# A change to a kernel

A Trainium2 kernel in Tile. Each change is traced through the code before it is run; then its result is given, and at the end why.

## The inputs

From the reference program:

~~~python
D_MODEL = 1024
BATCH = 1
SEQ = 128
DEPTH = 1
DEC_BATCH = 1
DEC_SEQ = 1024
PAST_LEN = 256
GRID_W = 64
MIX_W = D_MODEL
FOURIER_W = D_MODEL // 4
FOURIER_HEADS = 4
FOURIER_DH = FOURIER_W // FOURIER_HEADS
MLSTM_W = 3 * D_MODEL // 8
MLSTM_HEADS = 4
MLSTM_DH = MLSTM_W // MLSTM_HEADS
S5_W = MIX_W - FOURIER_W - MLSTM_W
S5_GROUP_CH = 16
S5_GROUPS = S5_W // S5_GROUP_CH
S5_STATE = 64
N_GATES = 2 * 2 * MLSTM_HEADS
P_IN = FOURIER_W + 3 * MLSTM_W + N_GATES + MLSTM_W + S5_W
D_FF = -(-8 * D_MODEL // (3 * 256)) * 256
CHUNK = 128
EPS = 1e-6
kernel_name = "hybrid_fnet_mlstm_s5_prefix_dit_step"
F32 = jnp.float32
~~~

The reference program's inputs, by name, type and shape:

~~~text
x_prompt: float32 [1, 128, 1024]
x_sample: float32 [1, 1024, 1024]
state_mlstm_C: float32 [1, 1, 2, 4, 96, 96]
state_mlstm_n: float32 [1, 1, 2, 4, 96]
state_mlstm_m: float32 [1, 1, 2, 4]
state_s5_re: float32 [1, 1, 2, 24, 64]
state_s5_im: float32 [1, 1, 2, 24, 64]
c: float32 [1, 1024]
c_ctx: float32 [1024]
w_ada: float32 [1, 1024, 6144]
b_ada: float32 [1, 6144]
norm1_w: float32 [1, 1024]
norm2_w: float32 [1, 1024]
w_in: float32 [1, 1024, 2192]
b_gates: float32 [1, 16]
w_fourier: float32 [1, 256, 256]
mlstm_norm_w: float32 [1, 384]
s5_lambda_re: float32 [1, 2, 24, 64]
s5_lambda_im: float32 [1, 2, 24, 64]
s5_log_step: float32 [1, 2, 24]
s5_b_re: float32 [1, 24, 64, 16]
s5_b_im: float32 [1, 24, 64, 16]
s5_c_re: float32 [1, 24, 16, 64]
s5_c_im: float32 [1, 24, 16, 64]
s5_d: float32 [1, 24, 16]
w_glu: float32 [1, 384, 768]
w_out: float32 [1, 1024, 1024]
w_gate: float32 [1, 1024, 2816]
w_up: float32 [1, 1024, 2816]
w_down: float32 [1, 2816, 1024]
norm_f: float32 [1024]
~~~

## The kernel

This version passes the check below. Parts that the changes do not touch are left out, as marked.

~~~python
from bisect import bisect_left
from collections import defaultdict
from contextlib import ExitStack
import numpy as np
import concourse.bass as bass
import concourse.tile as tile
from concourse import mybir
from concourse._compat import with_exitstack
F32 = mybir.dt.float32
F32R = mybir.dt.float32r
BF16 = mybir.dt.bfloat16
AF = mybir.ActivationFunctionType
# ... lines 13 to 16 left out
D = 1024
NT = 9
NTOK = 1152
NB = 3
BL = 384
H = 4
DH = 96
G = 24
HG = 2
NS = G // HG
NP = 146
# ... lines 28 to 74 left out
class Pool:
    def __init__(self, w, pool, bufs):
        self.w, self.pool, self.bufs, self.hist, self.kept = w, pool, bufs, defaultdict(list), {}
    def place(self, shape, dt, name, bufs=None):
        self.kept[name] = self.tile(shape, dt, name, bufs=bufs)
    def tile(self, shape, dt, name, tag=None, bufs=None):
        if (tag or name) in self.kept:
            return self.kept.pop(tag or name)
        n = self.bufs if bufs is None else bufs
        t = self.pool.tile(shape, dt, name=name, tag=tag or name, bufs=n)
        h = self.hist[tag or name]
        h.append(t.tensor.name)
        if len(h) > n:
            self.w.free[h[-1]] = self.w.last.get(h[-1 - n], 0.0)
        return t
class Weaver:
# ... lines 91 to 94 left out
        self.done, self.streams, self.order = set(), {}, {}
        self.banks, self.idle = banks, {i: 0.0 for i in range(8)}
        self.held, self.fed = {}, {}
# ... lines 98 to 105 left out
    def slot(self, busy, t, cost):
# ... lines 107 to 109 left out
        first, begin = i, min(t, busy[i][0]) if i < len(busy) else t
# ... lines 111 to 132 left out
    def has(self, *names):
        return lambda: all(n in self.done for n in names)
    def bank(self, *shapes, keep=0):
        yield lambda: len(self.idle) >= len(shapes) + keep
        out = []
        for sh in shapes:
            i = min(self.idle, key=self.idle.get)
            t = self.banks.tile(sh, F32, name=f"bank{i}", tag=f"bank{i}", bufs=1)
            self.free[t.tensor.name] = self.idle.pop(i)
            self.held[t.tensor.name] = i
            out.append(t)
        return out
    def give(self, *tiles):
        for t in tiles:
            n = t.tensor.name
            self.idle[self.held.pop(n)] = self.last.get(n, 0.0)
    def add(self, name, gen, prio):
        self.streams[name] = [gen, None]
        self.order[name] = prio
# ... lines 152 to 167 left out
    def run(self, *until):
        while not all(n in self.done for n in until):
            best = None
            for name in sorted(self.streams, key=self.order.get):
                h = self.head(name)
                if isinstance(h, Either):
                    h = [min(h, key=lambda s: self.start(s) + s.cost)]
                if h is not None:
                    t = self.start(h[0] if isinstance(h, list) else h)
                    if best is None or t < best[0] - 1.0:
                        best = (t, name, h)
            if best is None:
                if any(self.head(n) is not None for n in list(self.streams)) or all(n in self.done for n in until):
                    continue
                raise RuntimeError(f"streams are stuck: {list(self.streams)}")
            for s in best[2] if isinstance(best[2], list) else [best[2]]:
                self.emit(s)
            self.streams[best[1]][1] = None
@with_exitstack
def tile_trunk(ctx, tc, I, O, dbg=None):
# ... lines 188 to 190 left out
    V, S, P_, T, Q = (Engine(k, e) for k, e in zip("VSPTQ", (nc.vector, nc.scalar, nc.gpsimd, nc.tensor, nc.sync)))
    VP = object()
    wv = Weaver(ctx.enter_context(tc.tile_pool(name="pp", bufs=1, space=PSUM)))
    has, bank, give, add, run, done = wv.has, wv.bank, wv.give, wv.add, wv.run, wv.done
    def show(name, ap):
        if dbg is not None and name in dbg:
            t = nc.dram_tensor("dbg_" + name, tuple(ap.shape), F32, kind="ExternalOutput").ap()
            nc.sync.dma_start(t, ap if ap.dtype == F32 else ap.bitcast(F32))
    def pool(stack, name, bufs=1, side=None):
        return Pool(wv, stack.enter_context(tc.tile_pool(name=name, bufs=bufs, side=side, reuse_waits="tile")), bufs)
    const = pool(ctx, "const")
    small = pool(ctx, "small", 2)
    dram = ctx.enter_context(tc.tile_pool(name="dram", bufs=1, space=DRAM))
    def mm3(out, lh, ll, rh, rl, first, last, upon=False):
        return [T.matmul(out, lh, rl, start=first, stop=False, skip_group_check=upon),
                T.matmul(out, ll, rh, start=False, stop=False, skip_group_check=upon),
                T.matmul(out, lh, rh, start=False, stop=last, skip_group_check=upon)]
    def tt(e, out, a, b, op):
        if e is VP:
            return Either(tt(x, out, a, b, op) for x in (V, P_))
        return e.tensor_tensor(out=out, in0=a, in1=b, op=op)
# ... lines 212 to 216 left out
        return V.scalar_tensor_tensor(out=out, in0=a, scalar=s, in1=b, op0=op0, op1=op1)
    def act(out, a, f, **k):
        return S.activation(out=out, in_=a, func=f, **k)
# ... lines 220 to 222 left out
    def feed(name, items, make, depth):
        f = wv.fed[name] = [[], 0]
        def stream():
            for n, it in enumerate(items):
                yield lambda n=n: n - f[1] < (depth(n) if callable(depth) else depth)
                t = yield from make(it)
                f[0].append(t)
        return stream()
    def take(name):
        f = wv.fed[name]
        yield lambda: len(f[0]) > 0
        return f[0].pop(0)
    def used(name):
        wv.fed[name][1] += 1
# ... lines 237 to 240 left out
        yield lambda n=f[2]: n - f[1] < depth
# ... lines 242 to 251 left out
    def rstd_of(ss, n, width, tag, bufs=None):
# ... lines 253 to 263 left out
    def cst(name, shape, src=None, pl=const, eng=P_):
# ... lines 265 to 273 left out
        return dram.tile(shape, F32, name=n)
# ... lines 275 to 280 left out
    x1_d = scratch("x1_d", [NT, 128, D])
    nit_d = scratch("nit_d", [2, NT, H, 128])
    g_d = scratch("g_d", [2, 2, D])
# ... lines 284 to 303 left out
    AB = [const.tile([128, 4, 2, 2], F32, name=f"AB{i}") for i in range(4)]
    ADA = [(0, 2, 1, 3), (4, 5, 6, 8, 7, 9, 10, 11)]
    def ada_loads(part, raw_of, depth):
        def load(it):
            j, k0 = it
            raw = yield from raw_of()
# ... lines 310 to 361 left out
    def norm_turn(pl):
        cur = []
        def make(it):
            b, k = it
            if k == 0:
                cur[:] = yield from take("xs")
            ps, = yield from bank([128, BL], keep=1)
            yield [T.transpose(ps[:, i * 128:(i + 1) * 128], cur[i][:, k * 128:(k + 1) * 128], ident) for i in range(3)]
            if k == 7:
                for i in range(3):
                    used("x")
            if k % 4 == 0:
                yield has(f"affine0{k // 4}")
            t = pl.tile([128, BL], F32, name="xt", tag="xt", bufs=3)
            ab = AB[k // 4]
            for a, e, st in ([(0, BL, 0)] if b < 2 else [(0, 256, 0), (256, BL, 1)]):
                yield act(t[:, a:e], ps[:, a:e], AF.Identity, scale=ab[:, k % 4, 0, st:st + 1], bias=ab[:, k % 4, 1, st:st + 1])
            give(ps)
            return t
# ... lines 381 to 391 left out
    def load_x(t, c):
        return Q.dma_start(t, I["x_sample"][c * 128:(c + 1) * 128] if c < 8 else I["x_prompt"])
    def norm_first(pl):
        def make(c):
            yield has(("wa24", "wa12", "wa14")[c] if c < 3 else "adafeed")
            x = pl.tile([128, D], F32, name="x", tag="x", bufs=XS)
            yield load_x(x, c)
            return x
        add("xfeed", feed("x", range(NT), make, XS), 4)
        ss = pl.tile([128, NT], F32, name="ss")
        def scale(b):
            xt = []
            for i in range(3):
                x = yield from take("x")
                sq = pl.tile([128, D], BF16, name="sq", bufs=1)
# ... lines 407 to 450 left out
    def wfeed_make(n):
        yield has("wa32")
        raw = wp.tile([128, 8, 128], F32, name="wraw", bufs=2)
        yield Q.dma_start(raw, I["w_feat"][n])
        i = next(wturn) % 2
        hi = wp.tile([128, 8, 128], F32R, name=f"whi{i}")
        lo = wp.tile([128, 8, 128], F32R, name=f"wlo{i}")
        yield from split(raw, hi, lo, P_)
        return hi, lo
    def project(kinds, batch=1):
        tiles = [(kd, g) for kd in kinds for g in range(KINDS[kd][1])]
        for t0 in range(0, len(tiles), batch):
            cur = tiles[t0:t0 + batch]
            ws, sts = [], []
            for b in range(NB):
                yield has(f"x{b}")
                for n, (kd, g) in enumerate(cur):
                    if b == 0:
                        ws.append((yield from take("wfeat")))
                        sts.append(wp.tile([128, 8 * NP], F32, name="st", bufs=2))
                    hi, lo = ws[n]
# ... lines 472 to 477 left out
    def project_out(kinds):
        for _ in range(NB * sum(KINDS[kd][1] for kd in kinds)):
            kd, g, b, st, ps = yield from take("pev")
# ... lines 481 to 496 left out
    def s5_small(pl):
# ... lines 498 to 524 left out
        lr, li, st = sm("lr"), sm("li"), sm("stp")
# ... lines 526 to 534 left out
        yield act(lam8, x, AF.Exp, scale=8.0)
# ... lines 536 to 545 left out
        cs, sn = sm("cs"), sm("sn")
# ... lines 547 to 551 left out
        for i in range(4):
            pr, pi_, pn = sm(f"pwr{i}"), sm(f"pwi{i}"), sm(f"pwn{i}")
# ... lines 554 to 561 left out
        sq = [(cs, sn)]
# ... lines 563 to 577 left out
        yield V.reciprocal(out=den, in_=den)
# ... lines 579 to 626 left out
    def s5_out(pl):
        cw, dd = L5["cw"], L5["dd"]
        for s in range(NS):
# ... lines 630 to 638 left out
            wo = pl.tile([128, 2, HG, 128], F32, name="wo", bufs=2)
# ... lines 640 to 681 left out
    def s5_run(pl, par, x0, fin):
# ... lines 683 to 688 left out
        for pr in range(par, G // 2, 2):
# ... lines 690 to 696 left out
            pS = yield from bank([128, 2, NP], [128, 2, NP], keep=2)
# ... lines 698 to 738 left out
            wo, tm = L5["out", pr]
# ... lines 740 to 766 left out
    avec = ml.tile([128, 2, NT, H], F32, name="avec")
# ... lines 768 to 773 left out
    def vg_feed(pl):
        def make(k0):
            raw = pl.tile([128, 2, 400], F32, name="vraw", bufs=2)
            yield Q.dma_start(raw, I["w_vg"][:, k0:k0 + 2])
            hi = pl.tile([128, 2, 400], F32R, name=f"vhi{k0}")
            lo = pl.tile([128, 2, 400], F32R, name=f"vlo{k0}")
            yield from split(raw, hi, lo, VP)
            return hi, lo
        return feed("vg", range(0, 8, 2), make, 4)
    def vg_project(pl):
        ws = []
# ... lines 785 to 787 left out
        for c in range(NT):
# ... lines 789 to 791 left out
            for k in range(8):
                if c == 0 and k % 2 == 0:
                    ws.append((yield from take("vg")))
                hi, lo = ws[k // 2]
# ... lines 796 to 804 left out
    def mlstm_prep(mp_):
# ... lines 806 to 828 left out
        yield act(e, e, AF.Exp, scale=-1.0)
        yield act(e, e, AF.Ln, bias=1.0)
        yield tt(V, lf, lf, e, ALU.subtract)
        for t in range(2):
            src = [lf[:, :, d, :] if t == 0 else g4[:, :, d, 0, :] for d in range(2)]
# ... lines 834 to 849 left out
        yield V.tensor_tensor_scan(out=bS, data0=one, data1=L[:, 0], initial=0.0, op0=ALU.mult, op1=ALU.add)
        yield V.tensor_tensor_scan(out=mL, data0=L[:, 0], data1=L[:, 1], initial=-3.0e38, op0=ALU.add, op1=ALU.max)
# ... lines 852 to 866 left out
        yield act(it, nm, AF.Exp, bias=mpc)
        fl = L[:, 0]
        yield act(fl, mS, AF.Exp, scale=-1.0)
        for d in range(2):
            yield Q.dma_start(O[4][0, 0, d, :].unsqueeze(1), mS[32 + 64 * d:36 + 64 * d, 127:128])
        pn, = yield from bank([128, 2, 100], keep=1)
        for t, src in ((0, nm), (1, it)):
# ... lines 874 to 889 left out
        for t, (u, src) in enumerate(((mL, fl), (bS, it))):
# ... lines 891 to 907 left out
            return raws.tile([128, 1024], F32, name="fraw").rearrange("p (k j) -> p k j", k=2)
# ... lines 909 to 924 left out
    for n, shape, k in (("wo", [128, 2, HG, 128], 2), ("tm", [128, HG, 128], 2), ("R", [16, HG, 15, 16], 1), ("wi", [128, HG, 2, 128], 2),
                        ("bp0", [128, HG, 8, 16], 1), ("bp1", [128, HG, 8, 16], 1), ("fo", [128, 2, G], 1), ("cf0", [128, G], 1), ("cf1", [128, G], 1)):
# ... lines 927 to 937 left out
        return raws.tile([128, 1024], F32, name="fraw").rearrange("p (k j) -> p k j", k=2)
# ... lines 939 to 953 left out
    def glu_weights(gp, yp):
        def make(k):
            raw = yp.tile([128, 768], F32, name="wgr")
            yield Q.dma_start(raw, I["w_glu"][:, k])
            w = [gp.tile([128, 768], F32R, name=f"wg{i}{k}") for i in range(2)]
            yield from split(raw, w[0], w[1], P_)
            return w
        return feed("gluw", range(3), make, 3)
    def glu_load(gp):
        def make(k):
            yield has(*[f"y{p}" for p in range(4 * k, 4 * k + 4)])
            yT = gp.tile([128, 8, 144], F32, name="yT", bufs=2)
            yield Q.dma_start(yT, y_d[8 * k:8 * k + 8].rearrange("g c t n -> (g c) t n"))
            return yT
        return feed("yT", range(3), make, 2)
    def glu_feed(gp):
        def make(k):
            yT = yield from take("yT")
            yield has(f"xfree{k}")
            y = [unit("t", k, i, "y", (8, 144)) for i in range(2)]
            yield from split(yT, y[0], y[1], V)
            used("yT")
            return (yield from take("gluw")), y
        return feed("glu", range(3), make, 3)
    def glu(gp):
        wy = []
        for b in range(NB):
            ns = slice(48 * b, 48 * b + 48)
            for i in range(3):
                pg = yield from bank([128, 8, 48], [128, 8, 48])
                sg_ = gp.tile([128, 8, 48], F32, name="sgl", bufs=2)
                so = gp.tile([128, 48, 8], F32, name="so", bufs=2)
                for j in (1, 0):
                    cs = slice(384 * j + 128 * i, 384 * j + 128 * i + 128)
# ... lines 988 to 1008 left out
    def kv_feed(pl):
        def make(c):
            yield has("k0", "k1", "k2")
            kc = yield from load_heads(pl, k_d, c, "skc", 2)
            va = yield from load_va(pl, c, "sva", 2)
            return kc, va
        return feed("kc", order, make, 2)
    def kv_weight(pl):
        def make(c):
            kc, va = yield from take("kc")
            yield has("prep")
            pk, = yield from bank([128, H, 96], keep=2)
            yield [T.transpose(pk[:, h], kc[:, h], ident[:96, :96]) for h in range(H)]
            kt = pl.tile([128, H, 96], F32, name="kt", bufs=3)
            yield act(kt, pk, AF.Copy)
            give(pk)
            wvv = pl.tile([128, H, 2, 97], F32, name="wv", bufs=2)
            for d in range(2):
                yield tt(V if d else P_, wvv[:, :, d], va, wvec[:, d, c].unsqueeze(2).to_broadcast([128, H, 97]), ALU.mult)
            used("kc")
            return kt, wvv
        return feed("kw", order, make, 2)
    def mlstm_states(pl):
# ... lines 1032 to 1035 left out
        def decayed(d, c):
            dc = pl.tile([96, H, 97], F32, name="dc", bufs=2)
            g = gcol(d, c)
            yield tt(P_, dc, Cst[d][:, c], ends[:96, 1, g:g + 4].unsqueeze(2).to_broadcast([96, H, 97]), ALU.mult)
            return dc
        hp = [slice(0, 2), slice(2, 4)]
        for c in order:
            kt, wvv = yield from take("kw")
            pkv = yield from bank([96, 2, 2, 97], [96, 2, 2, 97], keep=1)
# ... lines 1045 to 1048 left out
            used("kw")
            if c == 8:
                for d in range(2):
# ... lines 1052 to 1054 left out
                    yield P_.dma_start(O[2][0, 0, d].rearrange("h k e -> k h e"), cn[:, :, 0:96])
                    yield P_.dma_start(O[3][0, 0, d].rearrange("h k -> k h"), cn[:, :, 96])
# ... lines 1057 to 1067 left out
    def fourier(fp):
        fc = {n: fp.tile([128, 128], F32, name=n) for n in ("cch", "sch", "crw", "srw", "nsrw", "ccl", "nscl", "cpr", "nspr")}
        wf = fp.tile([128, 2, 256], F32, name="wf")
        for n in ("cch", "sch"):
            yield Q.dma_start(fc[n], I[n])
        yield Q.dma_start(wf, I["w_four"])
        for n in ("crw", "srw", "nsrw", "ccl", "nscl", "cpr", "nspr"):
            yield Q.dma_start(fc[n], I[n])
        mcs = fp.tile([128, 2, 512], F32, name="mcs")
        for kt in range(2):
            pm, = yield from bank([128, 512], keep=1)
# ... lines 1079 to 1086 left out
        add("zfeed", feed("z", range(9), zload, 3), 20)
        def to_ab(_):
            z = yield from take("z")
            pa, = yield from bank([128, 512], keep=1)
            for kt in range(2):
                yield T.matmul(pa, z[:, kt], mcs[:, kt], start=kt == 0, stop=kt == 1)
            used("z")
# ... lines 1094 to 1097 left out
        add("ab", feed("ab", range(9), to_ab, 2), 29)
        for cl in range(8):
            ab = yield from take("ab")
            pv, = yield from bank([128, 512], keep=1)
# ... lines 1102 to 1105 left out
            used("ab")
# ... lines 1107 to 1117 left out
        yield has("vstore", "ab")
        add("vfeed", feed("v", range(8), vload, 4), 20)
        for b in range(NB):
            yield lambda b=b: len(MF) > b
            po = yield from bank([128, BL], [128, BL], keep=1)
            for i in range(3):
                c = 3 * b + i
                if c < 8:
                    t, cm, sm2 = (yield from take("v")), fc["ccl"], fc["nscl"]
                else:
                    t, cm, sm2 = (yield from take("ab")), fc["cpr"], fc["nspr"]
                for ft in range(2):
                    o = po[ft][:, i * 128:(i + 1) * 128]
                    yield [T.matmul(o, t[:, ft * 128:ft * 128 + 128], cm, start=True, stop=False),
                           T.matmul(o, t[:, 256 + ft * 128:256 + ft * 128 + 128], sm2, start=False, stop=True)]
                if c < 8:
                    used("v")
            for ft in range(2):
                yield from split(po[ft], MF[b][0][:, ft], MF[b][1][:, ft], V)
            give(*po)
            done.add(f"mf{b}")
    VS = 2
    def v_store(fp):
        wv.fed["pv"] = [[], 0]
        for _ in range(8):
            cl, pv = yield from take("pv")
# ... lines 1144 to 1147 left out
    MF = []
    sg = ctx.enter_context(ExitStack())
    gp = pool(sg, "glu")
    with ExitStack() as sy:
# ... lines 1152 to 1157 left out
        run("proj", "ada")
# ... lines 1159 to 1163 left out
        add("vstore", v_store(four), 28)
        add("fourier", fourier(four), 30)
        run("prep", "glufeed")
# ... lines 1167 to 1170 left out
    run("glu", "states")
    sg.close()
    MT = [[unit("t", b, i, "mt", (3, BL)) for i in range(2)] for b in range(NB)]
    front = []
    def mlstm_front(pl):
        nxt = {}
        def loads(c):
            nxt[c] = ((yield from load_heads(pl, q_d, c, "qc", 3)), (yield from load_heads(pl, k_d, c, "kc", 2)),
                      (yield from load_va(pl, c, "va", 3)))
        def nload(c, d):
            nb = pl.tile([128, H, 128], F32, name="nb", bufs=2)
            yield Q.dma_start(nb, nit_d[d, c if d == 0 or c == 8 else 7 - c].unsqueeze(0).to_broadcast([128, H, 128]))
            nxt[c, d] = nb
        yield from loads(0)
        yield from nload(0, 0)
        for c in range(NT):
            if c > 1:
                yield has(f"pn{c - 2}")
            if c + 1 < NT:
                yield from loads(c + 1)
            qc, kc, va = nxt.pop(c)
            out = []
            pS, = yield from bank([128, H, 128], keep=1)
            for h in range(H):
                yield T.matmul(pS[:, h], kc[:, h], qc[:, h], start=True, stop=True)
            for d in range(2):
                if d == 0:
                    yield from nload(c, 1)
# ... lines 1199 to 1210 stand in the diff
            add(f"back{c}", mlstm_back(pl, c), c)
    def mlstm_back(pl, c):
        b, i = divmod(c, 3)
        cs = slice(i * 128, (i + 1) * 128)
        if c > 1:
            yield has(f"m{c - 2}")
# ... lines 1217 to 1249 stand in the diff
        hf = hh.rearrange("p h e -> p (h e)")
        yield [T.transpose(pt[:, j], hf[:, j * 128:(j + 1) * 128], ident) for j in range(3)]
        mt = pl.tile([128, 3, 128], F32, name=f"mt{c % 2}")
        yield tt(V, mt, pt, og, ALU.mult)
        give(pt)
# ... lines 1255 to 1356 stand in the diff
        for i, c in enumerate(cs):
            yield ts(V, x1[c], x1[c], r[:, i:i + 1], ALU.mult)
    def affined(cs, k, t):
        ps, = yield from bank([128, len(cs), 128], keep=1)
        yield [T.transpose(ps[:, i], x1[c][:, k * 128:(k + 1) * 128], ident) for i, c in enumerate(cs)]
        yield has(f"affine1{k // 4}")
        ab, st = AB[2 + k // 4], int(cs[0] == 8)
        yield act(t, ps, AF.Identity, scale=ab[:, k % 4, 0, st:st + 1], bias=ab[:, k % 4, 1, st:st + 1])
        give(ps)
    def norm_h0():
        yield has(*[f"x1_{c}" for c in range(4)])
        yield from scaled(range(4))
        for k in range(8):
            if k % 4 == 0:
                yield has(f"ob{k // 4}")
                Y["12"[k // 4] + "1"] = [unit("f", k // 4, n, "y2", (4, 512)) for n in range(2)]
            t = xw.tile([128, 512], F32, name="xt", bufs=4)
            yield from affined(range(4), k, t)
            hi, lo = Y["12"[k // 4] + "1"]
            yield from split(t, hi[:, k % 4], lo[:, k % 4], V)
        for _ in range(4):
            used("x1")
    def norm_h1():
# ... lines 1380 to 1385 left out
        def unit_of(i, name):
            yield has(f"wo{i}")
            return wo_unit(i, name).rearrange("p (k t) -> p k t", k=4)
        def new(q, *at):
            us = []
            for n, i in enumerate(at):
                us.append((yield from unit_of(i, f"{q}{n}")))
# ... lines 1393 to 1395 left out
        for k in KS:
            b12.append(xw.tile([128, 512], F32, name="xt", bufs=4))
# ... lines 1398 to 1406 left out
        for k in KS:
            yield from affined(range(4, 8), k + 4, b22[:, k])
            if k == 0:
                yield has("obf")
                Y["22"] = [unit("f", 2, n, "y2", (4, 512)) for n in range(2)]
            yield from split(b22[:, k], *[u[:, k] for u in Y["22"]], VP)
        for _ in range(4):
            used("x1")
# ... lines 1415 to 1426 left out
        yield from new("T4", 7, 2)
        for k in KS:
            d, e = (xw.tile([128, 512], F32, name=n, bufs=b) for n, b in (("xd", 2), ("xt", 4)))
            yield tt(VP, d, f("21", k)[0], f("T2", k)[0], ALU.subtract)
            yield tt(VP, e, f("21", k)[1], f("T2", k)[1], ALU.subtract)
            yield tt(VP, d, d, e, ALU.add)
            yield from split(d, *part["T4"][k], VP)
        done.add("T4")
    def norm_p():
        yield has("x1_8", "norm_h0")
        yield from scaled([8])
        YP.extend(unit("t", 0, n, "yp", (8, 128)) for n in range(2))
        for k0 in range(0, 8, 2):
            t = xw.tile([128, 2, 128], F32, name="xtp")
            for k in range(2):
# ... lines 1442 to 1448 stand in the diff
    h_d = [scratch(f"h_d{g}", [7, b - a, 128, 512]) for g, (a, b) in enumerate(GROUPS)]
    hp_d = [scratch(f"hp_d{g}", [3, b - a, 128, 128]) for g, (a, b) in enumerate(GROUPS)]
    for n in ("r0", "r1", "S"):
        wv.fed[n] = [[], 0, 0]
    def weights1():
        def cut(h, raw):
            yield from room(f"r{h}", 1)
            yield has(f"ob{1 + h}")
            rs = [unit("t", 1 + h, n, "r", (4, 2, 128)) for n in range(2)]
            yield from split(raw, *rs, VP)
            push(f"r{h}", rs)
        def fraw():
            t = yield from take("fraw")
            return t.rearrange("p (k d j) -> p k d j", k=4, d=2)
        def part(h):
            raw = yield from fraw()
            yield from cut(h, raw)
            return raw
        def psplit(src):
            yield from room("S", 2)
            s = [fa.tile([128, 4, 128], F32R, name=f"s{n}", bufs=2) for n in "hl"]
            yield from split(src, *s, VP)
            push("S", s)
        for n in range(2 * NG):
            w0 = yield from part(0)
            if n < 2:
                used("fraw")
                w1 = yield from part(1)
                used("fraw")
                continue
            w1 = yield from fraw()
# ... lines 1480 to 1487 left out
            used("fraw")
            yield tt(VP, w1[:, :, 0], w1[:, :, 0], d, ALU.subtract)
            yield from psplit(w1[:, :, 0])
            used("fraw")
    def prod(ps, w, q):
        for k in range(4):
            yield mm3(ps, w[0][:, k], w[1][:, k], Y[q][0][:, k], Y[q][1][:, k], k == 0, k == 3)
    def prompt(bp, h, r):
        yield has("norm_p")
        for k in range(4):
            yield mm3(bp, YP[0][:, 4 * h + k], YP[1][:, 4 * h + k], r[0][:, k], r[1][:, k], h == 0 and k == 0, h == 1 and k == 3)
    def prompt_out(i, up, bp, pg, pl):
        hp = pl.tile([128, 2, 128], F32, name=f"hp{up}")
        if not up:
            yield act(hp, bp, AF.Silu)
            pg.append(hp)
# ... lines 1504 to 1507 left out
    def prompt_store(i, hp, pl):
# ... lines 1509 to 1514 left out
        q = P_ if i == NG - 1 else Q
# ... lines 1516 to 1519 left out
    def gate_up():
# ... lines 1521 to 1523 left out
        for i in range(1, NG):
# ... lines 1525 to 1527 left out
    def first_unit():
        gate, val, pg = {}, {}, []
        for up in range(2):
            r0 = yield from take("r0")
            ab = []
            for d in range(2):
# ... lines 1534 to 1537 left out
                if up:
                    t = xw.tile([128, D], F32, name="xr", bufs=5)
                    ab.append((t[:, 0:512], t[:, 512:1024]))
                else:
                    ab.append([L5["fpu"].tile([128, 512], F32, name="pu", bufs=4) for _ in range(2)])
# ... lines 1543 to 1560 left out
            r1 = yield from take("r1")
# ... lines 1562 to 1564 left out
            bp, = yield from bank([128, 2, 128], keep=1)
            yield from prompt(bp, 0, r0)
            used("r0")
# ... lines 1568 to 1570 left out
            used("r1")
            hp = yield from prompt_out(0, up, bp, pg, L5["fpu"])
        pend.append((0, hp, L5["fpu"]))
# ... lines 1574 to 1578 left out
        yield from put("P1", val[0])
# ... lines 1580 to 1584 left out
    def gate_or_up(i, up, sg, pg):
        r = [(yield from take("r0")), None]
        g, n, _ = where[i]
        if up and i == NG - 1:
# ... lines 1589 to 1591 left out
        def spart(ps, q):
            s = yield from take("S")
            yield from prod(ps, s, q)
            used("S")
        def fresh(name, bufs):
            return L5["ffb"].tile([128, 512], F32, name=name, bufs=bufs)
        def store(m, t):
            yield (P_ if i == NG - 1 else Q).dma_start(h_d[g][MS.index(m), n], t)
        def hsum(m, a, b, op, out=None):
            t = L5["ffb"].tile([128, 512], F32, name="hs", bufs=3) if out is None else out
# ... lines 1602 to 1604 left out
        def hidden(q):
            if q != 1:
                yield from store({3: "P4", 0: "P1", 2: "P2"}[q], sg[q])
# ... lines 1608 to 1612 left out
        def result(q, src):
            if not up:
                sg[q] = fresh("sg", 5)
                yield act(sg[q], src, AF.Silu)
            else:
                yield tt(VP, sg[q], src, sg[q], ALU.mult)
# ... lines 1619 to 1624 left out
        if pend:
            yield from prompt_store(*pend.pop())
        bp, = yield from bank([128, 2, 128], keep=1)
        yield from prompt(bp, 0, r[0])
        used("r0")
# ... lines 1630 to 1646 left out
        bc, = yield from bank([128, 512], keep=1)
        r[1] = yield from take("r1")
# ... lines 1649 to 1657 left out
        used("r1")
# ... lines 1659 to 1666 left out
        if up:
            pend.append((i, hp, L5["ffb"]))
            if i == NG - 1:
                yield from prompt_store(*pend.pop())
    def down_start():
        yield has("last_up")
        raw = [L5["ffb"].tile([128, 512], F32, name=f"{n}raw") for n in "hw"]
        yield Q.dma_start(raw[0], h_d[0][0, 0])
        yield Q.dma_start(raw[1], I["w_down"][1, 0, :, 0:512])
        hs, ws = [[L5["ffb"].tile([128, 512], F32R, name=f"{n}{x}") for x in "hl"] for n in "hw"]
        yield from split(raw[0], *hs, VP)
        yield from split(raw[1], *ws, VP)
        early = []
        yield has("gate_up")
        for t in range(4):
            early.extend((yield from bank([128, 512], keep=1)))
            yield mm3(early[t], *[x[:, chunk_slice(t)] for x in hs], *ws, True, False)
        L5["early"] = early
# ... lines 1685 to 1691 stand in the diff
        run("fourier")
# ... lines 1693 to 1699 stand in the diff
    fa = pool(so_, "ffa", side="right")
    done.add("woB")
    xst, xsa = ctx.enter_context(ExitStack()), ctx.enter_context(ExitStack())
    xw = pool(xst, "xw")
    xa = pool(xsa, "xa")
    ss2 = xw.tile([128, NT], F32, name="ss2")
    add("x1evac", evac_x1(), 9)
    add("x1feed", x1_feed(xw), 19)
    add("norm_h0", norm_h0(), 10)
    add("norm_h1", norm_h1(), 11)
    add("norm_p", norm_p(), 12)
    run("woutfeed")
    add("weights1", weights1(), 21)
    add("gate_up", gate_up(), 50)
    run("out", "x1evac")
    xsa.close()
    L5["fpu"] = pool(so_, "fpu", side="right")
    done.add("fpu")
    run("norm_h1", "norm_p", "unit0")
# ... lines 1719 to 1722 left out
    run("gate_up", "down_start")
# ... lines 1724 to 1730 left out
    acc = [acc_p.tile([128, D], F32, name=f"acc{c}") for c in range(NT)]
    fin_ = pool(dst, "fin")
    nf = fin_.tile([128, D], F32, name="nf")
    g2bc, g2p = (fin_.tile([128, D], F32, name=n) for n in ("g2bc", "g2p"))
    sqd = fin_.tile([128, 512], BF16, name="sqd")
    cols = [slice(0, 512), slice(512, 1024)]
# ... lines 1737 to 1741 left out
    SIZE = [b - a for a, b in GROUPS]
    STEPS = [(m, g) for m in MS for g in range(NGR)]
    PROMPT = {"P2": 1, "P1": 0, "P3": 2, "P7": 0}
    turn = defaultdict(int)
    def ring(name, n, shape, dt=F32):
        i = turn[name] % n
        turn[name] += 1
        return fd.tile(shape, dt, name=f"{name}{i}", bufs=1)
    def hraw_feed():
        def make(it):
            m, g = it
            if it == STEPS[1]:
                yield has("wp0")
            t = ring("hr", 3, [128, 3, 512])[:, 0:SIZE[g]]
            yield Q.dma_start(t, h_d[g][MS.index(m)].rearrange("i p t -> p i t"))
            return t
        return feed("hr", STEPS, make, 3)
    def hp_feed():
        def make(it):
            m, g = it
            yield has("wp1")
            t = ring("hpr", 2, [128, 3, 128])[:, 0:SIZE[g]]
            yield Q.dma_start(t, hp_d[g][PROMPT[m]].rearrange("i p t -> p i t"))
            return t
        return feed("hpr", [it for it in STEPS if it[0] in PROMPT], make, 2)
    def cut3(r, hs, parts=(slice(None),), eng_lo=VP):
        for i in parts:
            yield from split(r[:, i], *[x[:, i] for x in hs], eng_lo)
    def h_ops():
        for m, g in STEPS:
            r = yield from take("hr")
            yield from room("oh", OHS)
            t = ring("oh", OHS, [128, 2, 3, 512], F32R)
            hs = [t[:, x, 0:SIZE[g]] for x in range(2)]
            yield from (cut3(r, hs, (1, 2), V) if (m, g) == STEPS[0] else cut3(r, hs))
            used("hr")
            push("oh", hs)
            done.add(f"oh{turn['oh'] - 1}")
    def hp_ops():
        for m, g in STEPS:
            if m in PROMPT:
                if (m, g) == STEPS[0]:
                    yield has("ow1", "oh1")
                r = yield from take("hpr")
                yield from room("hp", 2)
                t = ring("hp", 2, [128, 2, 3, 128], F32R)
                hs = [t[:, x, 0:SIZE[g]] for x in range(2)]
                yield from split(r, *hs, VP)
                used("hpr")
                push("hp", hs)
    KEEP = {"12": "kt", "22": "k22"}
    LOADS = [(m, q, g) for m, qs in (("P2", ("21",)), ("P5", ("12", "11")), ("P3", ("22",)), ("P1", ("11",)), ("P7", ("12",)), ("P4", ("21",)))
             for g in range(NGR) for q in qs]
    KT, K22 = {}, {}
    def w_feed():
        count = iter(range(len(LOADS)))
        def make(it):
            m, q, g = it
            a, b = GROUPS[g]
            if (m, q) in (("P5", "12"), ("P3", "22")):
                t = fd.tile([128, SIZE[g], 512], F32, name=f"{KEEP[q]}{g}")
            else:
                t = ring("wp", WPS, [128, 3, 512])[:, 0:SIZE[g]]
            yield Q.dma_start(t, I["w_down"][int(q[0]) - 1, a:b, :, cols[int(q[1]) - 1]].rearrange("i p d -> p i d"))
            done.add(f"wp{next(count)}")
            return t
        return feed("wp", LOADS, make, lambda n: WPS + KEPT[n])
    KEPT = [sum((m, q) in (("P5", "12"), ("P3", "22")) for m, q, g in LOADS[:n]) for n in range(len(LOADS))]
    def w_ops():
        for m, g in STEPS:
            kept = False
            if m == "P5":
                KT[g] = yield from take("wp")
            w = KT[g] if m == "P6" else (yield from take("wp"))
            if m == "P5":
                yield tt(VP, KT[g], KT[g], w, ALU.subtract)
                used("wp")
                w, kept = KT[g], True
            elif m == "P3":
                K22[g], kept = w, True
            elif m == "P6":
                yield tt(VP, w, K22[g], w, ALU.subtract)
                kept = True
            elif m == "P7":
                yield tt(VP, w, w, K22[g], ALU.subtract)
            elif m == "P4":
# ... lines 1828 to 1830 left out
            ws = [t[:, x, 0:SIZE[g]] for x in range(2)]
            yield from (cut3(w, ws, (1, 2, 0), V) if (m, g) == STEPS[0] else cut3(w, ws))
            if not kept:
                used("wp")
            push("ow", ws)
            done.add(f"ow{turn['ow'] - 1}")
    BEGIN = {"P2", "P5", "P1"}
    END = {"P2", "P3", "P4"}
    def down():
        pp = {}
        ps = list(L5["early"])
        for m in MS:
            held = []
            def row(t, hs, ws, i, first, last):
                if first:
                    ps[t], = yield from bank([128, 512])
                yield mm3(ps[t], hs[0][:, i, chunk_slice(t)], hs[1][:, i, chunk_slice(t)], ws[0][:, i], ws[1][:, i], first, last, m not in BEGIN)
                if last:
                    push("out", (m, t, ps[t]))
            for g in range(NGR):
                ws = yield from take("ow")
                hs = yield from take("oh")
                if m == MS[-1] and g >= NGR - 2:
                    held.append((g, hs, ws))
                    continue
                for i in range(SIZE[g]):
                    if (m, g, i) != (MS[0], 0, 0):
                        for t in range(4):
                            yield from row(t, hs, ws, i, m in BEGIN and g == i == 0, (g, i) == (NGR - 1, SIZE[-1] - 1))
                if m in PROMPT:
                    j, first = (0, m == "P2") if m in ("P2", "P1") else (1, m == "P3")
# ... lines 1862 to 1899 left out
    def xfeed():
        def make(n):
            yield lambda: n < len(PLACES)
            c, j = PLACES[n]
            x = fin_.tile([128, 512], F32, name="xf", bufs=4)
            yield Q.dma_start(x, x1_d[c][:, cols[j]])
            return x
# ... lines 1907 to 1937 left out
        for cs in [slice(0, D)] if c != 7 else cols:
# ... lines 1939 to 2024 left out
def build(inputs, dbg=None):
    import concourse.bacc as bacc
    nc = bacc.Bacc("TRN2", target_bir_lowering=False, num_devices=1)
    arrays, I = {}, {}
    for name, a in layouts(inputs).items():
        arrays[f"in_{name}_dram"] = a
        I[name] = nc.dram_tensor(f"in_{name}_dram", a.shape, mybir.dt.from_np(a.dtype), kind="ExternalInput").ap()
# ... lines 2032 to 2042 left out
~~~

## The check

Each version is built for the chip and then run in the instruction-level simulator with its race detector on. The run must end, and the outputs must be finite and agree with the reference within bounds. A version can fail by a data race, a semaphore race, a deadlock, NaN or inf, wrong values, a read of memory that it has not written, or a refusal by the build. The simulator fills memory that was never written with NaN and refuses most reads of bytes that still belong to an earlier tile. Tile gives a tile its slot at its first write; tiles of one tag take their slots in the order in which the code first writes them, while other ready work may be reordered; a deadlock over slots is found when the kernel is built.

## Change 1, to the kernel above

~~~diff
--- before.py
+++ after.py
@@ -1199,12 +1199,11 @@
                 elif c + 1 < NT:
                     yield from nload(c + 1, 0)
                 nb = nxt.pop((c, d))
-                e = pl.tile([128, H, 128], F32, name="eD", bufs=2)
+                p = pl.tile([128, H, 128], F32, name=f"P{d}", bufs=2)
                 yield tt(VP, nb, nb, masks[d].unsqueeze(1).to_broadcast([128, H, 128]), ALU.add)
                 for h in range(H):
-                    yield act(e[:, h], nb[:, h], AF.Exp, bias=avec[:, d, c, h:h + 1])
-                p = pl.tile([128, H, 128], F32, name=f"P{d}", bufs=2)
-                yield tt(V, p, e, pS, ALU.mult)
+                    yield act(p[:, h], nb[:, h], AF.Exp, bias=avec[:, d, c, h:h + 1])
+                yield tt(V, p, p, pS, ALU.mult)
                 out.append((p, qc, va))
             give(pS)
             front.append(out)
@@ -1217,33 +1216,35 @@
         og = pl.tile([128, 3, 128], F32, name="og", bufs=2)
         yield Q.dma_start(og, o_d[:, chunk_slice(c)].rearrange("(i p) t -> p i t", i=3))
         hs = []
+        if c:
+            yield has(f"nu{c - 1}")
         for d, (p, qc, va) in enumerate(front[c]):
             g = gcol(d, c)
             pn = yield from bank(*[[128, H, 97]] * (1 + (c < 8)), keep=1)
             for h in range(H):
                 yield [T.matmul(pn[0][:, h], p[:, h], va[:, h], start=True, stop=True)] + ([
                        T.matmul(pn[1][:, h], qc[:, h], Cst[d][:, c, h], start=True, stop=True)] if c < 8 else [])
-            nu = pn[0]
+            nu, so = pl.tile([128, H, 97], F32, name=f"nu{d}"), pn[0]
             if c < 8:
-                nu = pl.tile([128, H, 97], F32, name=f"nu{d}")
                 yield tt(V, nu, pn[1], flr[:, 1, g:g + 4].unsqueeze(2).to_broadcast([128, H, 97]), ALU.mult)
                 yield tt(V, nu, nu, pn[0], ALU.add)
                 give(*pn)
+                so = nu
             r = pl.tile([128, H], F32, name=f"r{c % 2}", bufs=2)
-            yield act(r, nu[:, :, 96], AF.Abs)
+            yield act(r, so[:, :, 96], AF.Abs)
             yield tt(V, r, r, flr[:, 0, g:g + 4], ALU.max)
             yield V.reciprocal(out=r, in_=r)
-            hh = pl.tile([128, H, 96], F32, name=f"h{d}", bufs=2)
-            yield tt(V, hh, nu[:, :, 0:96], r.unsqueeze(2).to_broadcast([128, H, 96]), ALU.mult)
+            yield tt(V, nu[:, :, 0:96], so[:, :, 0:96], r.unsqueeze(2).to_broadcast([128, H, 96]), ALU.mult)
             if c == 8:
                 give(*pn)
-            hs.append(hh)
+            hs.append(nu[:, :, 0:96])
         done.add(f"pn{c}")
-        hh, sq = hs
+        hh, sq = pl.tile([128, H, 96], F32, name="h", bufs=2), hs[0]
         yield tt(VP, hh, hs[0], hs[1], ALU.add)
         s4 = pl.tile([128, H], F32, name=f"s4{c % 2}")
         for h in range(H):
             yield act(sq[:, h], hh[:, h], AF.Square, accum_out=s4[:, h:h + 1])
+        done.add(f"nu{c}")
         rr = yield from rstd_of(s4, H, DH, f"r2{c % 2}")
         yield tt(V, hh, hh, rr.unsqueeze(2).to_broadcast([128, H, 96]), ALU.mult)
         pt, = yield from bank([128, 3, 128], keep=1)
@@ -1255,102 +1256,114 @@
         yield from split(mt, MT[b][0][:, :, cs], MT[b][1][:, :, cs], VP)
         done.add(f"m{c}")
     x1, x1_banks = {}, {}
+    ssh = const.tile([128, 2, NT], F32, name="ssh")
     Y, YP, R2 = {}, [], {}
     def raw_feed():
         yield has("araw1")
         def make(src):
             raw = raws.tile([128, 1024], F32, name="fraw")
-            yield Q.dma_start(raw, src)
+            yield Q.dma_start(raw.rearrange("p (k c) -> p k c", k=2) if len(src.shape) == 3 else raw, src)
             return raw
-        yield from feed("fraw", [I["w_out"][k] for k in range(8)] + [I[n][i, h].rearrange("p k d j -> p (k d j)") for i in range(NG)
+        yield from feed("fraw", [I["w_out"][2 * k:2 * k + 2, :, 512 * j:512 * j + 512].rearrange("k p c -> p k c") for j in range(2) for k in range(4)] + [I[n][i, h].rearrange("p k d j -> p (k d j)") for i in range(NG)
                     for n in ("w_gate", "w_up") for h in range(2)], make, RAWS)
     def wout_feed():
-        def make(k):
+        def make(u):
             raw = yield from take("fraw")
-            if k >= WOA:
-                yield has("woB" if k > WOM else "woM")
-            t = wo_unit(k, f"wo{k}")
+            if u >= WOA:
+                yield has("woB" if u > WOM else "woM")
+            t = wo_unit(u, f"wo{u}")
             hi, lo = t[:, 0:D], t[:, D:2 * D]
             yield from split(raw, hi, lo, VP)
             used("fraw")
-            return hi, lo
+            return [x.rearrange("p (k c) -> p k c", k=2) for x in (hi, lo)]
         return feed("wout", range(8), make, 8)
     def wo_unit(k, name):
         p = L5["woA" if k < WOA else "woB" if k > WOM else "woM"]
         return p.tile([128, 2 * D], F32R, name=name, tag=f"wo{k}")
+    def out_project():
+        for j in range(2):
+            ws, po = [], {}
+            def mm(c, ks):
+                b, i = divmod(c, 3)
+                cs = slice(i * 128, (i + 1) * 128)
+                for k in ks:
+                    if len(ws) <= k // 2:
+                        ws.append((yield from take("wout")))
+                    m = [(MF[b][n][:, (k + 2) % 5] if k < 5 else MT[b][n][:, k - 5])[:, cs] for n in range(2)]
+                    w = [x[:, k % 2] for x in ws[k // 2]]
+                    yield mm3(po[c], *m, *w, k == 0, k == 7)
+                    if c == 8 and k % 2:
+                        done.add(f"wo{4 * j + k // 2}")
+                    if j and c == 8 and k == 4:
+                        done.add("obf")
+            def begin(c):
+                yield lambda c=c: len(MF) > c // 3
+                po[c], = yield from bank([128, 512], keep=0 if j else 2)
+                yield from mm(c, range(3))
+                yield has(f"mf{c // 3}")
+                yield from mm(c, range(3, 5))
+            if j == 0:
+                yield has("vstore")
+                yield from begin(0)
+            for c in range(NT):
+                if j:
+                    yield from begin(c)
+                elif c + 1 < NT:
+                    yield from begin(c + 1)
+                yield has(f"m{c}")
+                yield from mm(c, range(5, 8))
+                x1_banks[c, j] = po.pop(c)
+                if j and c % 3 == 2:
+                    done.add(f"ob{c // 3}")
+        done.add("out")
+    def halved(c, j):
+        js = slice(512 * j, 512 * j + 512)
+        return I["x_sample"][c * 128:(c + 1) * 128, js] if c < 8 else I["x_prompt"][:, js]
+    def gated(pl, c, j, x, g1):
+        yield lambda: (c, j) in x1_banks
+        po = x1_banks[c, j]
+        t = pl.tile([128, 512], F32, name="gt", bufs=2)
+        yield tt(V, t, po, g1, ALU.mult)
+        give(po)
+        yield tt(VP, x, x, t, ALU.add)
+        sq = pl.tile([128, 512], F32, name="gt", bufs=2)
+        yield act(sq[:, 0:256].bitcast(BF16), x, AF.Square, accum_out=ssh[:, j, c:c + 1])
+    def gate_row(pl, c, j):
+        g1 = pl.tile([128, 512], F32, name="g1")
+        yield Q.dma_start(g1, g_d[0, c // 8:c // 8 + 1, 512 * j:512 * j + 512].to_broadcast([128, 512]))
+        return g1
+    def xh_feed(pl):
+        def make(c):
+            x = pl.tile([128, 512], F32, name="xh", bufs=3)
+            yield Q.dma_start(x, halved(c, 0))
+            return x
+        return feed("xh", range(NT), make, 3)
+    def evac_x0(pl):
+        for c in range(NT):
+            if c in (0, 8):
+                g1 = yield from gate_row(pl, c, 0)
+            x = yield from take("xh")
+            yield from gated(pl, c, 0, x, g1)
+            yield Q.dma_start(x1_d[c][:, 0:512], x)
+            used("xh")
+            done.add(f"x0_{c}")
     def x1_feed(xw):
         def make(c):
             x = xw.tile([128, D], F32, name="xr", bufs=5)
-            yield load_x(x, c)
+            yield has(f"x0_{c}")
+            yield Q.dma_start(x[:, 512:], halved(c, 1))
+            yield Q.dma_start(x[:, 0:512], x1_d[c][:, 0:512])
             return x
         return feed("x1", range(NT), make, 5)
-    def out_project():
-        ws = []
-        def mm(b, i, k, po):
-            cs = slice(i * 128, (i + 1) * 128)
-            m = [(MF[b][n][:, (k + 2) % 5] if k < 5 else MT[b][n][:, k - 5])[:, cs] for n in range(2)]
-            st = []
-            for f, (lh, rh) in enumerate(((m[0], ws[k][1]), (m[1], ws[k][0]), (m[0], ws[k][0]))):
-                for j in range(2):
-                    st.append(T.matmul(po[j], lh, rh[:, j * 512:(j + 1) * 512], start=k == 0 and f == 0, stop=k == 7 and f == 2))
-            return st
-        for b in range(NB):
-            if b == 0:
-                pos = []
-                yield has("vstore")
-                for i in range(2):
-                    pos.append((yield from bank([128, 512], [128, 512], keep=2)))
-                for k in range(5):
-                    ws.append((yield from take("wout")))
-                    if k == 3:
-                        yield has("mf0")
-                    for i in range(2):
-                        yield mm(b, i, k, pos[i])
-                for k in range(5, 8):
-                    ws.append((yield from take("wout")))
-                    for i in range(2):
-                        if k == 5:
-                            yield has(f"m{i}")
-                        yield mm(b, i, k, pos[i])
-                pos.append((yield from bank([128, 512], [128, 512])))
-                yield has("m2")
-                for k in range(8):
-                    yield mm(b, 2, k, pos[2])
-                for i in range(3):
-                    x1_banks[i] = pos[i]
-            else:
-                for i in range(3):
-                    po = yield from bank([128, 512], [128, 512])
-                    for k in range(8):
-                        if k == 3:
-                            yield has(f"mf{b}")
-                        if k == 5:
-                            yield has(f"m{3 * b + i}")
-                        yield mm(b, i, k, po)
-                        if b == 2 and i == 2:
-                            done.add(f"wo{k}")
-                            if k == 4:
-                                done.add("obf")
-                    x1_banks[3 * b + i] = po
-            done.add(f"ob{b}")
     def evac_x1():
         for c in range(NT):
             if c in (0, 8):
-                g1 = xa.tile([128, D], F32, name="g1")
-                yield Q.dma_start(g1, g_d[0, c // 8:c // 8 + 1].to_broadcast([128, D]))
+                g1 = yield from gate_row(xa, c, 1)
             x = yield from take("x1")
             x1[c] = x
-            yield lambda c=c: c in x1_banks
-            po = x1_banks[c]
-            for j in range(2):
-                js = slice(j * 512, (j + 1) * 512)
-                t = xa.tile([128, 512], F32, name="gt", bufs=2)
-                yield tt(V, t, po[j], g1[:, js], ALU.mult)
-                yield tt(P_, x[:, js], x[:, js], t, ALU.add)
-            give(*po)
-            yield Q.dma_start(x1_d[c], x)
-            sq = xa.tile([128, 512], F32, name="gt", bufs=2)
-            yield act(sq.bitcast(BF16), x, AF.Square, accum_out=ss2[:, c:c + 1])
+            yield from gated(xa, c, 1, x[:, 512:], g1)
+            yield Q.dma_start(x1_d[c][:, 512:], x[:, 512:])
+            yield tt(V, ss2[:, c:c + 1], ssh[:, 0, c:c + 1], ssh[:, 1, c:c + 1], ALU.add)
             done.add(f"x1_{c}")
     def scaled(cs):
         r = yield from rstd_of(ss2[:, cs[0]:cs[-1] + 1], len(cs), D, f"r1{len(cs)}")
@@ -1442,7 +1455,7 @@
                 yield from affined([8], k0 + k, t[:, k:k + 1])
             yield from split(t, *[y[:, k0:k0 + 2] for y in YP], VP)
     NG = NFF // 2
-    WOA, WOM = 2, 4
+    WOA, WOM = 2, 3
     GROUPS = [(0, 3), (3, 6), (6, 9), (9, 11)]
     MS = ("P2", "P5", "P3", "P1", "P6", "P7", "P4")
     where = {i: (g, i - a, b - a) for g, (a, b) in enumerate(GROUPS) for i in range(a, b)}
@@ -1685,7 +1698,14 @@
     fsb = ctx.enter_context(ExitStack())
     with ExitStack() as sm_:
         mw = pool(sm_, "mw")
+        for n, shape, k in (("mt0", [128, 3, 128], 1), ("mt1", [128, 3, 128], 1), ("og", [128, 3, 128], 2), ("nu0", [128, H, 97], 1),
+                            ("nu1", [128, H, 97], 1), ("h", [128, H, 96], 2), ("xh", [128, 512], 3), ("gt", [128, 512], 2), ("g1", [128, 512], 1),
+                            ("va", [128, H, 97], 3), ("qc", [96, H, 128], 3), ("kc", [96, H, 128], 2), ("nb", [128, H, 128], 2),
+                            ("P0", [128, H, 128], 2), ("P1", [128, H, 128], 2)):
+            mw.place(shape, F32, n, k)
         add("front", mlstm_front(mw), 0)
+        add("xhfeed", xh_feed(mw), 19)
+        add("x0evac", evac_x0(mw), 9)
         add("fraw", raw_feed(), 24)
         add("woutfeed", wout_feed(), 25)
         add("out", out_project(), 40)
@@ -1693,7 +1713,7 @@
         sf_.close()
         L5["woM"] = pool(so_, "woM", side="right")
         done.add("woM")
-        run("front", *[f"m{c}" for c in range(NT)])
+        run("front", "x0evac")
     mst.close()
     mlst.close()
     L5["woB"] = pool(so_, "woB", side="right")
~~~

### Trace

1. Hunks in order.
 - Front: tile `eD` goes. `Exp` writes `P{d}` (bufs 2), which is multiplied in place by PSUM `pS`.
 - Back: `nu0`/`nu1` (bufs 1) replace the two-buffered `h0`/`h1`; a single `h` (bufs 2) is added, with the new event `nu{c}`.
 - Output projection: `w_out` comes as units u = 4j+k of two k rows by 512 columns, with one bank per (c, j). New streams are `xhfeed` and `x0evac`, and `ssh` is a new const tile. `x1_d` is written and read back by halves.
 - `WOM` goes from 4 to 3. `mw.place` lists 15 tags. The run waits for `front` and `x0evac`.

2. `P{d}`. Does exp of chunk c+2 overwrite a `P` that a back stage has yet to read? Front c waits `has(f"pn{c - 2}")`, and `done.add(f"pn{c}")` follows the matmuls that read `p`. At c=2, P0 of chunk 0 has had its matmuls emitted, and Tile orders the slot reuse. `tt(V, p, p, pS, ...)` has one PSUM input and identical in and out patterns. `give(pS)` still comes after both directions.

3. `nu{d}` has one slot. Back c=1 waits `has("nu0")` before any write. That event is added after `tt(VP, hh, hs[0], hs[1])` and the four `Square` calls, which are the last users of nu0 and nu1 (`sq` is `hs[0]`). Later lines use only `hh`, `s4` and `rr`. Hence chunk 1's tiles are first written after every access to chunk 0's has been emitted, and so on to c=8. No cycle: nu{c-1} does not depend on back c.

4. In-place arithmetic at c<8: `r` is taken from `so[:, :, 96]` with so=nu, and then columns 0:96 are scaled by `r`. Column 96 is not overwritten. At c=8, so=pn[0]; nu is new and only 0:96 is written. Are columns never written read? `hs.append(nu[:, :, 0:96])` bounds all reads. `give(*pn)` follows the scaling multiply, so the bank is not released early. `pn[1]` exists only for c<8, which is where it is used.

5. `h` bufs 2: back c waits `m{c-2}`, and `mt`, the last reader's product, comes before that. `hf` rearranges `h`, which is contiguous 4x96=384, so the strided nu never meets the rearrange.

6. Weights. The source `[2k:2k+2, :, 512j:...]` rearranged to p k c is [128,2,512]; it has 3 dims, so `raw` is viewed as 2x512. The gate and up sources have 2 dims and keep the plain path. For j=0, `ws` takes u 0..3; for j=1, u 4..7. At k=5 `ws[2][:, 1]` is row 5 of w_out: correct. `mm3(po[c], *m, *w, ...)` gives (hi,lo),(hi,lo), with start at k=0 and stop at k=7. Each chunk owns a bank, so begin(c+1) interleaved with chunk c cannot clear the other's written-bits; the Trainium skill's PSUM page makes that clearing per bank and quadrant.

7. Pools and waiting. u=0,1 sit in woA, u=2,3 in woM, u=4..7 in woB. `run("front", "x0evac")` precedes `done.add("woB")`. Does x0evac need woB? It needs only (c,0), thus u 0..3, available once `woM` is added after the fourier run. j=1 waits in `take("wout")` holding a single bank, after m8. No cycle.

8. Banks while the front runs. Output holds po[c] and po[c+1], plus finished banks that x0evac drains; `begin` for j=0 needs 3 idle. Front holds one and the preceding back one (`pt`); with two for output, 8-4=4 are idle, and a back needs 3 (two plus keep). A third output bank leaves 3 and still suffices. Only one back is in the `pn` stage until its nu event, and pn is given back before it. x0evac needs `xh` and no bank.

9. Banks in j=1, keep=0. Can output starve `affined`, which needs 2 idle? `xr` has 5 buffers, so chunks 0..4 can be evacuated before norm_h0 ends; the remaining 5..8 hold at most 4 banks. At least three stay idle, since `gate_up`'s first unit can hold one more. norm_h0's k=4 needs ob1, which comes after chunk 5 of j=1, and that is reachable.

10. Reuse events. `ob{b}`, `obf` are added only in j=1 (`if j and ...`), so MF and MT units are not overwritten between passes. `wo{4 * j + k // 2}` is added at c=8 for odd k, after both rows of the unit: its last read in that pass. wo4 now lives in woB, and `wo_unit` picks the same pool for the T names.

11. Streams. `xh` has depth 3 and bufs 3; `used("xh")` follows the store. `gt` alternates t and sq. `sq[:, 0:256].bitcast(BF16)` is 512 elements, matching x. `g1` is reloaded at c=8 after chunk 7's reads were emitted. On GpSimd, `tt(VP, x, x, t)` touches only SBUF; the PSUM product is on V.

12. DRAM round trip. `x1_d[c][:, 0:512]` is stored by x0evac before `x0_{c}`, and x1_feed waits that event before reading. The skill's DMA page says two DMAs on one queue are not ordered without a completion wait; `x1_d` is a pool DRAM tile, whose read-after-write Tile tracks and waits for. Both halves of `xr` are loaded before `scaled` uses them. Final `xfeed` reads both halves, both stored. `ssh[:, 0, c]` is written before the `x0_{c}` that x1_feed waits on, and `ssh[:, 1, c]` just before the add into `ss2`, so each column is defined.

13. Placement. `kept.pop` hands each placed tile to the first `tile` call of that tag. Shapes agree where printed: og, nu, h, xh, gt, g1, nb, P, mt. For qc, kc and va the loaders are left out; their uses (`kc[:, h]` against pS [128,H,128], `va` against [128,H,97]) agree with the listed shapes.

14. Space. The mw tags listed sum to 3072 mt + 3072 og + 3104 nu + 3072 h + 6144 xh + 4096 gt + 2048 g1 + 4656 va + 6144 qc + 4096 kc + 4096 nb + 8192 P = 51792 bytes. Formerly eD 4096 and h0/h1 6144 stood in place of h, xh, gt and g1: 46672. Growth is 5120 bytes, while woM loses one 8192-byte unit; during fourier, before woM exists, the growth stands alone. The total cannot be formed, as the other pools' lines are left out.

15. Weighing. No printed line yields a race, a cycle, an unwritten read or a wrong product. The riskiest new access is the read-back of `x1_d`'s left half, closed by `yield has(f"x0_{c}")` with Tile's tracking of the DRAM tile; next is one-slot `nu`, closed by `has(f"nu{c - 1}")`. What remains is a space refusal with fourier's pool open. The forecast is a pass.

Verdict before the run: it passes the check (chance of passing: 77 in 100).

### Result

The version passed the check.

## Why change 1 passed

A near version deadlocked:

~~~text
DeadlockException: Deadlock detected!
Tile nu0_5210 (needed by I-5212, InstTensorTensor from kernel.py::120) is waiting for a slot of tag 'nu0' (without tag= or offset=, a tile's tag is its name) of pool 'mw' (bufs=1); all of that tag's slots are held by nu0_5035.
Tile nb_5283 (needed by I-5284, InstDMACopy from kernel.py::120) is waiting for a slot of tag 'nb' (without tag= or offset=, a tile's tag is its name) of pool 'mw' (bufs=2); all of that tag's slots are held by nb_5172, nb_5235.
If the tiles on a line above must be live at the same time, raise bufs= for their tag or give some of them another tag.
  line 2055, in kernel: nc, arrays = build(inputs)
[cut]
~~~

From that version to this one:

~~~diff
--- before.py
+++ after.py
@@ -1217,4 +1217,6 @@
         yield Q.dma_start(og, o_d[:, chunk_slice(c)].rearrange("(i p) t -> p i t", i=3))
         hs = []
+        if c:
+            yield has(f"nu{c - 1}")
         for d, (p, qc, va) in enumerate(front[c]):
             g = gcol(d, c)
@@ -1243,4 +1245,5 @@
         for h in range(H):
             yield act(sq[:, h], hh[:, h], AF.Square, accum_out=s4[:, h:h + 1])
+        done.add(f"nu{c}")
         rr = yield from rstd_of(s4, H, DH, f"r2{c % 2}")
         yield tt(V, hh, hh, rr.unsqueeze(2).to_broadcast([128, H, 96]), ALU.mult)
~~~

The weakest place is `nu0`/`nu1`. Each had one slot before the change too, since pool `mw` has one buffer by default; the change lets the tile live longer: `hs.append(nu[:, :, 0:96])` feeds the sum, and `sq` is `hs[0]`, so the four `Square` calls still write `nu0`.

`yield has(f"nu{c - 1}")` stops back c before its first `nu` write until `done.add(f"nu{c - 1}")`, which follows those `Square` calls. Every use of the old tile is therefore emitted before the next tile asks for the slot.

The near version lacks only these three lines, the guarded wait and the mark. Its message says `nu0_5210`, needed by InstTensorTensor I-5212, waits for a slot still held by `nu0_5035`. Without the wait the printed gate is `has(f"m{c - 2}")`, which lets two neighbouring backs interleave, so a new `nu0` write can be emitted ahead of the old tile's last uses. Likely a remaining use of `nu0_5035` sat behind the blocked write on an engine's queue; the message does not name that use. `nb_5283`, with both slots held, is likely stalled downstream.

The rule, from the message and the checker's stated behaviour: a slot is free only after its tile's uses, and one tag's tiles take slots in code order. The build finds the cycle, so no program reaches a chip.

The trace in hindsight. Step 3 decided it: it set the single slot of `nu{d}` against `has("nu0")` and placed the mark after the sum and the four squares, which is exactly what the near version lacked. One slip there: "Later lines use only `hh`, `s4` and `rr`"; they also use `pt`, `mt` and `og`, none of them `nu`, so the conclusion stands. The byte sums in step 14 recount correctly: 51792, 46672 and 5120. Step 13 rested on left-out loaders and step 14 on left-out pools; the pass settles the space doubt and shows that the banks of steps 8 and 9 sufficed for this build. Step 8's count of four idle banks leaves out the `fourier` stream, which can hold two more (`po`) beside the front until `run("fourier")` ends.

To carry over. When a change lengthens the life of a one-slot tile in interleaved streams, check that the next first write is emitted only after the old tile's last use, scratch writes included.
